# A change to a kernel

A Trainium2 kernel in Tile. Each change is traced through the code before it is run; then its result is given, and at the end why.

## The inputs

From the reference program:

~~~python
D_MODEL = 1024
BATCH = 1
SEQ = 1024
DEPTH = 1
N_MEM = 256
MIX_WIDTH = D_MODEL
POOL_WIDTH = MIX_WIDTH // 2
POOL_GROUPS = 4
POOL_GROUP_DIM = POOL_WIDTH // POOL_GROUPS
POOL_WINDOWS = (2, 4, 8, 16)
GLA_VALUE_WIDTH = MIX_WIDTH - POOL_WIDTH
GLA_KEY_WIDTH = GLA_VALUE_WIDTH // 2
GLA_HEADS = 4
GLA_DK = GLA_KEY_WIDTH // GLA_HEADS
GLA_DV = GLA_VALUE_WIDTH // GLA_HEADS
GLA_GATE_RANK = 16
GLA_GATE_NORMALIZER = 16.0
GLA_CHUNK = 64
OFF_Q = POOL_WIDTH
OFF_K = OFF_Q + GLA_KEY_WIDTH
OFF_V = OFF_K + GLA_KEY_WIDTH
OFF_G = OFF_V + GLA_VALUE_WIDTH
OFF_R = OFF_G + GLA_GATE_RANK
IN_PROJ_WIDTH = OFF_R + GLA_VALUE_WIDTH
XATTN_HEADS = 4
XATTN_HEAD_DIM = D_MODEL // XATTN_HEADS
D_FF = 2816
CONV_WIDTH = 3
EPS = 1e-6
kernel_name = 'hybrid_pool_gla_memxattn_convffn'
_drawn_inputs = setup_inputs
def setup_inputs(seed: int = 0) -> dict:
    key = jax.random.key(seed)
    ks = jax.random.split(key, 24)
    f32 = jnp.float32
    L = DEPTH
    def nrm(k, shape, scale):
        return jax.random.normal(k, shape, f32) * scale
    def gain(k, shape):
        return 1.0 + 0.05 * jax.random.normal(k, shape, f32)
    return {
        'x': jax.random.normal(ks[0], (BATCH, SEQ, D_MODEL), f32),
        'mem': jax.random.normal(ks[1], (BATCH, N_MEM, D_MODEL), f32),
        'norm_mix_w': gain(ks[2], (L, D_MODEL)),
        'w_in': nrm(ks[3], (L, D_MODEL, IN_PROJ_WIDTH), D_MODEL ** -0.5),
        'pool_w': nrm(ks[4], (L, POOL_GROUPS, POOL_GROUP_DIM, POOL_GROUP_DIM), POOL_GROUP_DIM ** -0.5),
        'pool_scale': 0.5 + 0.05 * jax.random.normal(ks[5], (L, POOL_WIDTH), f32),
        'gk_w2': nrm(ks[6], (L, GLA_GATE_RANK, GLA_KEY_WIDTH), GLA_GATE_RANK ** -0.5),
        'gk_b': nrm(ks[7], (L, GLA_KEY_WIDTH), 0.1),
        'gla_norm_w': gain(ks[8], (L, GLA_DV)),
        'w_out': nrm(ks[9], (L, MIX_WIDTH, D_MODEL), MIX_WIDTH ** -0.5),
        'norm_xattn_w': gain(ks[10], (L, D_MODEL)),
        'norm_mem_w': gain(ks[11], (L, D_MODEL)),
        'xattn_wq': nrm(ks[12], (L, D_MODEL, D_MODEL), D_MODEL ** -0.5),
        'xattn_wkv': nrm(ks[13], (L, D_MODEL, 2 * D_MODEL), D_MODEL ** -0.5),
        'xattn_wo': nrm(ks[14], (L, D_MODEL, D_MODEL), D_MODEL ** -0.5),
        'norm_ffn_w': gain(ks[15], (L, D_MODEL)),
        'ffn_w_up': nrm(ks[16], (L, D_MODEL, 2 * D_FF), D_MODEL ** -0.5),
        'ffn_conv_w': nrm(ks[17], (L, CONV_WIDTH, 2 * D_FF), CONV_WIDTH ** -0.5),
        'ffn_conv_b': nrm(ks[18], (L, 2 * D_FF), 0.01),
        'ffn_w_down': nrm(ks[19], (L, D_FF, D_MODEL), D_FF ** -0.5),
        'norm_final_w': gain(ks[20], (D_MODEL,)),
    }
def setup_inputs(seed=0):
    import zlib
    import numpy as np
    out = dict(_drawn_inputs(seed))
    spreads = {}
    factors = {'gk_b': 3.033,
     'norm_xattn_w': 8.0,
     'norm_mem_w': 7.453,
     'ffn_conv_b': 48.639,
     'norm_ffn_w': 8.0}
    for name, (base, spread) in spreads.items():
        noise = np.random.default_rng([zlib.crc32(name.encode()), seed]).standard_normal(out[name].shape)
        drawn = base * np.exp(spread * noise) if base else spread * noise
        out[name] = __import__('jax').numpy.asarray(drawn.astype(out[name].dtype))
    for name, factor in factors.items():
        out[name] = (out[name] * factor).astype(out[name].dtype)
    return out
~~~

## The kernel

This version passes the check below. Parts that the changes do not touch are left out, as marked.

~~~python
from contextlib import ExitStack
import concourse.bass as bass
import concourse.tile as tile
from concourse import mybir
from concourse.masks import make_identity
from concourse._compat import with_exitstack
F32 = mybir.dt.float32
F32R = mybir.dt.float32r
AF = mybir.ActivationFunctionType
ALU = mybir.AluOpType
AX = mybir.AxisListType
PSUM = bass.MemoryType.PSUM
P = 128
T = 1024
D = 1024
KT = D // P
TB = 512
NB = T // TB
M = 256
DFF = 2816
NF = DFF // P
EPS = 1e-6
WINDOWS = (2, 4, 8, 16)
HALO = 16
HK = KT // 2
OFF_Q, OFF_K, OFF_V, OFF_R = 512, 768, 1024, 1552
class Pair:
    def __init__(self, hi, lo):
        self.hi, self.lo = hi, lo
    def __getitem__(self, idx):
        return Pair(self.hi[idx], self.lo[idx])
@with_exitstack
def hybrid_layer(ctx: ExitStack, tc: tile.TileContext, x, mem, norm_mix_w, w_in, pool_w, pool_scale,
# ... lines 34 to 36 left out
    const = ctx.enter_context(tc.tile_pool(name="const", bufs=1))
    big = ctx.enter_context(tc.tile_pool(name="big", bufs=40))
    wts = ctx.enter_context(tc.tile_pool(name="wts", bufs=4))
    tmp = ctx.enter_context(tc.tile_pool(name="tmp", bufs=6))
    small = ctx.enter_context(tc.tile_pool(name="small", bufs=8))
    first = ExitStack()
    mixc = first.enter_context(tc.tile_pool(name="mixc", bufs=1))
    psA = ctx.enter_context(tc.tile_pool(name="psA", bufs=5, space=PSUM))
    psB = ctx.enter_context(tc.tile_pool(name="psB", bufs=3, space=PSUM))
    pin = tc.keep_in_program_order
    uid = [0]
    turn = [0]
    def nm(s):
        uid[0] += 1
        return f"{s}{uid[0]}"
    def f4(*shape):
        return big.tile([P, *shape], F32, tag="big", name=nm("f"))
    def r4(*shape):
        return big.tile([P, *shape], F32R, tag="big", name=nm("r"))
    def t2(n=528):
        return tmp.tile([P, n], F32, tag="tmp", name=nm("t"))
    def sc(n):
        return small.tile([P, n], F32, tag="small", name=nm("s"))
    def bankA():
        return psA.tile([P, 512], F32, tag="psA", name=nm("pa"))
    def bankB():
        return psB.tile([P, 512], F32, tag="psB", name=nm("pb"))
    def bankU():
        turn[0] += 1
        return (bankA if turn[0] % 8 in (0, 1, 5, 6, 7) else bankB)()
    def mm3(ps, l, r, start, stop):
        nc.tensor.matmul(ps, l.hi, r.hi, start=start, stop=False)
        nc.tensor.matmul(ps, l.hi, r.lo, start=False, stop=False)
        nc.tensor.matmul(ps, l.lo, r.hi, start=False, stop=stop)
    def split(dst, src, scale=None):
        if scale is None:
            nc.scalar.activation(dst.hi, src, AF.Copy)
            nc.vector.tensor_tensor(dst.lo, src, dst.hi.bitcast(F32), ALU.subtract)
        else:
            nc.scalar.activation(dst.hi, src, AF.Copy, scale=scale)
            nc.vector.scalar_tensor_tensor(dst.lo, src, scale, dst.hi.bitcast(F32), ALU.mult, ALU.subtract)
    def cols(src, c0):
        return chunk((src[:, c0:c0 + P].rearrange("(k p) c -> p k c", p=P), KT, P))
    def rows(src, k0, nk, c0, n, roomy=False):
        return chunk((src[k0 * P:(k0 + nk) * P, c0:c0 + n].rearrange("(k p) c -> p k c", p=P), nk, n), roomy)
    def wunit(src, a, b, roomy=False):
        if roomy:
            t = r4(2, a, b)
            w = Pair(t[:, 0], t[:, 1])
        else:
            w = Pair(wts.tile([P, a, b], F32R, tag="whi", name=nm("wh")),
                     wts.tile([P, a, b], F32R, tag="wlo", name=nm("wl")))
        ia = nc.scalar.activation(w.hi, src, AF.Copy)
        ib = nc.vector.tensor_tensor(w.lo, src, w.hi.bitcast(F32), ALU.subtract)
        if starting:
            pin(ia)
            pin(ib)
        return w
    def chunk(spec, lasting=False):
        src, a, b, roomy = *spec, early[0]
        raw = []
        def issue():
            if not raw:
                raw.append(f4(a, b) if roomy else wts.tile([P, a, b], F32, tag="wraw", bufs=2, name=nm("wr")))
                dma(raw[0], src)
        if roomy:
            issues.append(issue)
        def unit(half):
            issue()
            return wunit(raw[0][:, half * (a // 2):(half + 1) * (a // 2), :], a // 2, b, lasting)
        return [lambda: unit(0), lambda: unit(1)]
    early, issues = [False], []
    class Stream:
        AHEAD = 2
        def __init__(self):
            self.make, self.units, self.pos = [], [], 0
        def load(self, upto):
            while len(self.units) < min(upto, len(self.make)):
                self.units.append(self.make[len(self.units)]())
        def take(self, ahead=AHEAD):
            self.load(self.pos + 1 + ahead)
            w, self.units[self.pos] = self.units[self.pos], None
            self.pos += 1
            return w
    ws = Stream()
    starting, pinned = [True], [True]
    class Job:
        def __init__(self, specs, gen):
            self.specs, self.gen, self.done, self.open, self.limit = specs, gen, False, False, None
    plan = []
    def job(specs, gen):
        j = Job(specs, gen)
        for c in specs:
            ws.make.extend(c)
        plan.append(j)
        return j
    def step():
        if not plan or not plan[0].open:
            return None
        j = plan[0]
        if j.limit is not None:
            if j.limit == 0:
                return None
            j.limit -= 1
        if not hasattr(j.gen, "__next__"):
            j.gen = j.gen()
        for cost in j.gen:
            return cost
        j.done = True
        plan.pop(0)
        return 0.0
    def fill(us):
        while us > 0:
            c = step()
            if c is None:
                return
            us -= c
    def finish(j):
        while not j.done:
            plan[0].open, plan[0].limit = True, None
            step()
    def weave(chain):
        for us in chain:
            fill(us)
    def proj_feat(ps, h, n=TB):
        for k in range(KT):
            if k % 4 == 0:
                w = ws.take()
            mm3(ps, w[:, k % 4, :], h.k(k), k == 0, k == KT - 1)
            yield n * 3 / 2400
    def proj_tok(banks, feat, nk, step_k, n):
        for kc in range(0, nk, step_k // 2):
            w = ws.take()
            for i, ps in enumerate(banks):
                for kk in range(step_k // 2):
                    a = feat.k(kc + kk)
                    mm3(ps, a[:, i * P:(i + 1) * P], w[:, kk, :], kc + kk == 0, kc + kk == nk - 1)
                    yield n * 3 / 2400
    class Feat:
        def __init__(self, n, nk=KT):
            self.per = 1024 // n
            self.hi = [r4(self.per, n) for _ in range(nk // self.per)]
            self.lo = [r4(self.per, n) for _ in range(nk // self.per)]
        def k(self, k):
            return Pair(self.hi[k // self.per][:, k % self.per, :], self.lo[k // self.per][:, k % self.per, :])
        def slot(self, k):
            return Pair(self.hi[k // self.per], self.lo[k // self.per])
        def put(self, k0, nk, c0, n, src, scale=None):
            for j in range(0, nk, self.per):
                m = min(self.per, nk)
                t, o = (k0 + j) // self.per, (k0 + j) % self.per
                split(Pair(self.hi[t][:, o:o + m, c0:c0 + n], self.lo[t][:, o:o + m, c0:c0 + n]),
                      src[:, j:j + m, :], scale)
    class Parts:
        def __init__(self, n, *parts):
            self.n, self.parts = n, list(parts)
        def k(self, k):
            return self.parts[k // self.n].k(k % self.n)
        def slot(self, k):
            return self.parts[k // self.n].slot(k % self.n)
        def put(self, k0, nk, *a):
            self.parts[k0 // self.n].put(k0 % self.n, nk, *a)
    ident = const.tile([P, P], F32, name="ident")
    make_identity(nc, ident)
    halfneg = const.tile([P, 4], F32, name="halfneg")
    nc.gpsimd.memset(halfneg, -0.5)
    def dma(dst, src):
        ins = nc.sync.dma_start(out=dst, in_=src)
        if starting or pinned:
            pin(ins)
    def bcast_row(src, q=nc.gpsimd):
        w = f4(D)
        ins = q.dma_start(out=w, in_=src.partition_broadcast(P))
        if starting:
            pin(ins)
        return w
    def load_x(t):
        xt = f4(D)
        dma(xt, x[t * P:(t + 1) * P, :])
        return xt
    def inv_rms(xt, junk):
        ss, rs = sc(1), sc(1)
        nc.scalar.activation(junk, xt, AF.Square, accum_out=ss)
        nc.gpsimd.tensor_scalar(ss, ss, 1.0 / D, EPS, ALU.mult, ALU.add)
        nc.gpsimd.tensor_tensor(rs, ss, halfneg[:, 0:1], ALU.pow)
        return rs
    def normed(xt, wb):
        y = f4(D)
        nc.vector.scalar_tensor_tensor(y, xt, inv_rms(xt, y), wb, ALU.mult, ALU.mult)
        return y
    def put_T(xn, feat, c0):
        pss = []
        for q in range(2):
            ps = bankB()
            for j in range(4):
                nc.tensor.transpose(ps[:, j * P:(j + 1) * P], xn[:, (4 * q + j) * P:(4 * q + j + 1) * P], ident)
            pss.append(ps.rearrange("p (k c) -> p k c", k=4))
            feat.put(4 * q, 4, c0, P, pss[q])
        return pss
    def norm_feat(tiles, wb, feat, lead=6.0):
        ahead = normed(tiles[0](), wb)
        yield lead
        for i in range(len(tiles)):
            xn = ahead
            if i + 1 < len(tiles):
                ahead = normed(tiles[i + 1](), wb)
            put_T(xn, feat, i * P)
            yield 5.0
    hmix = [None, None]
    vv, gl, kf, qf, rr, mixs = ([None, None] for _ in range(6))
    def vg_job(b):
        def gen():
            v = vv[b] = [f4(2, 512), f4(2, 512)]
            g = gl[b] = t2(64).rearrange("p (t c) -> p t c", t=4)
            for half in range(2):
                banks = [bankA() for _ in range(4)]
                yield from proj_tok([ps[:, 0:264] for ps in banks], hmix[b], KT, 4, 264)
                for i, ps in enumerate(banks):
                    vt = v[i // 2][:, i % 2, :]
                    if half == 0:
                        nc.scalar.activation(vt[:, 0:264], ps[:, 0:264], AF.Copy)
                    else:
                        nc.vector.tensor_copy(g[:, i, :], ps[:, 248:264])
                        nc.scalar.activation(vt[:, 264:512], ps[:, 0:248], AF.Copy)
        return job([rows(w_in, kc, 4, OFF_V + half * 264, 264) for half in range(2) for kc in (0, 4)], gen)
    def feat_job(src, c0, nf, h, evac, n=TB):
        def gen():
            for f in range(nf):
                ps = bankA()
                yield from proj_feat(ps[:, 0:n], h(), n)
                evac(f, ps[:, 0:n])
        return job([cols(src, c0 + f * P) for f in range(nf)], gen)
    def kq_job(b, off, dst):
        def evac(f, ps):
            if f == 0:
                dst[b] = f4(2, TB)
            nc.scalar.activation(dst[b][:, f, :], ps, AF.Copy)
        return feat_job(w_in, off, 2, lambda: hmix[b], evac)
    def r_job(b):
        def evac(f, ps):
            if f == 0:
                rr[b] = [f4(2, TB), f4(2, TB)]
            nc.scalar.activation(rr[b][f // 2][:, f % 2, :], ps, AF.Copy)
        return feat_job(w_in, OFF_R, 4, lambda: hmix[b], evac)
    def pool_mm(b, g, pooled):
        ps = bankB()
        nc.tensor.matmul(ps, poolw[:, g, :], pooled[:, 0:TB], start=True, stop=True)
        split(mixs[b].k(g), ps, pscale(g))
    def pool_job(b):
        def gen():
            pend = None
            for g, w in enumerate(WINDOWS):
                ps = bankA()
                yield from proj_feat(ps, hmix[b])
                pt = t2()
                nc.vector.tensor_copy(pt[:, 0:HALO], phalo[:, g, :])
                nc.scalar.activation(pt[:, HALO:], ps, AF.Copy)
                if b + 1 < NB:
                    nc.vector.tensor_copy(phalo[:, g, :], pt[:, TB:])
                s, o = pt, 0
                for j in range(g + 1):
                    d = 1 << j
                    o += d
                    s2 = t2()
                    nc.vector.tensor_tensor(s2[:, o:], s[:, o:], s[:, o - d:TB + HALO - d], ALU.add)
                    s = s2
                pooled = s2 = t2()
                nc.vector.scalar_tensor_tensor(pooled[:, 0:TB], s[:, HALO:], 1.0 / w, pt[:, HALO:], ALU.mult,
                                               ALU.subtract)
                if b == 0:
                    nc.vector.tensor_tensor(pooled[:, 0:w], s[:, HALO:HALO + w], invcnt[:, 0:w], ALU.mult)
                    nc.vector.tensor_tensor(pooled[:, 0:w], pooled[:, 0:w], pt[:, HALO:HALO + w], ALU.subtract)
                if pend:
                    pool_mm(*pend)
                    yield 0.9
                pend = (b, g, pooled)
            pool_mm(*pend)
        return job([cols(w_in, g * P) for g in range(4)], gen)
    xres = [None] * 8
    tiles = [0]
    def tile_job(src, feat, b, c0):
        def gen():
            us = [ws.take(0) for _ in range(8)]
            tiles[0] = 0
            for i in range(4):
                for h in range(2):
                    ps = bankA()
                    for k in range(KT):
                        mm3(ps[:, 0:256], feat().k(k)[:, i * P:(i + 1) * P], us[4 * h + k // 2][:, k % 2, :],
                            k == 0, k == KT - 1)
                        yield 0.32
                    xr = xres[4 * b + i][:, c0 + h * 256:c0 + (h + 1) * 256]
                    nc.vector.tensor_tensor(xr, ps[:, 0:256], xr, ALU.add)
                tiles[0] = i + 1
        return job([rows(src, kc, 4, c0 + h * 256, 256, h == 1) for h in range(2) for kc in (0, 4)], gen)
    def tok_job(src, feat, b, c0, n, reload=False):
        sk = 1024 // n
        def gen():
            banks = [bankA() for _ in range(4)]
            yield from proj_tok([ps[:, 0:n] for ps in banks], feat(), KT, sk, n)
            if reload:
                for i in range(4):
                    xres[4 * b + i] = load_x(4 * b + i)
            for i in range(4):
                xr = xres[4 * b + i][:, c0:c0 + n]
                nc.vector.tensor_tensor(xr, banks[i][:, 0:n], xr, ALU.add)
        return job([rows(src, kc, sk, c0, n) for kc in range(0, KT, sk)], gen)
    att = {}
    def kmem_evac(f, ps):
        if f == 0:
            att["K"] = Feat(M)
        att["K"].put(f, 1, 0, M, ps.unsqueeze(1))
    def vmem_gen():
        V = att["V"] = [Pair(r4(D), r4(D)) for _ in range(2)]
        for half in range(2):
            banks = [bankA() for _ in range(2)]
            yield from proj_tok(banks, att["m"], KT, 2, 512)
            for i in range(2):
                split(V[i][:, half * 512:(half + 1) * 512], banks[i])
    hx, oo = [None, None], [None, None]
    def q_job(b, hd):
        def evac(f, ps):
            if f == 0:
                att["q", b, hd] = Feat(TB, 2)
            att["q", b, hd].put(f, 1, 0, TB, ps.unsqueeze(1), 0.0625)
        return feat_job(wq, hd * 256, 2, lambda: hx[b], evac)
    J = {}
# ... lines 364 to 373 left out
        for c0 in (0, 512):
# ... lines 375 to 382 left out
    def allow(*keys):
        for k in keys:
            J[k].open = True
    def load_m(i):
        mt = f4(D)
        dma(mt, mem[i * P:(i + 1) * P, :])
        return mt
# ... lines 390 to 395 left out
    for half in range(2):
# ... lines 397 to 400 left out
        rs = inv_rms(xt, y)
        for half in range(2):
# ... lines 403 to 417 left out
    tm = mixc.tile([P, 130], F32, name="tm")
# ... lines 419 to 427 left out
    invcnt = mixc.tile([P, 16], F32, name="invcnt")
    for t in range(16):
        pin(nc.gpsimd.memset(invcnt[:, t:t + 1], 1.0 / (t + 1)))
    glT = mixc.tile([17, TB], F32, name="glT")
    pin(nc.gpsimd.memset(glT, 1.0))
    qbd = mixc.tile([P, 2, 2, P], F32, name="qbd")
    pin(nc.gpsimd.memset(qbd, 0.0))
    state = mixc.tile([P, 2, P], F32, name="state")
    phalo = mixc.tile([P, 4, HALO], F32, name="phalo")
# ... lines 437 to 444 left out
    gkw = mixc.tile([17, 256], F32, name="gkw")
    pin(nc.sync.dma_start(out=gkw[0:16, :], in_=gk_w2))
    pin(nc.sync.dma_start(out=gkw[16:17, :], in_=gk_b.rearrange("(o c) -> o c", o=1)))
    poolw = mixc.tile([P, 4, P], F32, name="poolw")
    pin(nc.sync.dma_start(out=poolw, in_=pool_w.rearrange("g c d -> c g d")))
    vec = const.tile([P, 181], F32, name="vec")
    def make_vec():
        ps = bankB()
        nc.tensor.transpose(ps[:, 0:88], rows_a[0:88, :], ident[0:88, 0:88])
        nc.tensor.transpose(ps[:, 88:181], rows_b[0:93, :], ident[0:93, 0:93])
        nc.vector.tensor_copy(vec, ps[:, 0:181])
    def cw(j, f):
        return vec[:, j * 44 + f:j * 44 + f + 1]
    def cb(f):
        return vec[:, 132 + f:133 + f]
    def pscale(g):
        return vec[:, 176 + g:177 + g]
    gnw = vec[:, 180:181]
    def gla(b):
        lg = f4(4, 256)
        ps = bankB()
# ... lines 466 to 478 left out
        for ps, a in zs:
            nc.scalar.activation(a, a, AF.Exp, scale=-1.0)
        for ps, a in zs:
            nc.scalar.activation(a, a, AF.Ln, bias=1.0)
        for j, (ps, a) in enumerate(zs):
# ... lines 484 to 488 left out
        for c in range(4):
# ... lines 490 to 559 left out
            nc.vector.tensor_tensor(on3, po3, rs.unsqueeze(2).broadcast_to([P, 4, P]), ALU.mult)
            def close(on3=on3, c=c, cs=cs):
                finish(J["r", b])
                if c == 0:
                    for t in rr[b]:
                        nc.scalar.activation(t, t, AF.Silu)
                ps = bankB()
                for h in range(4):
                    nc.tensor.transpose(ps[:, h * P:(h + 1) * P], on3[:, h, :], ident)
                ps3 = ps.rearrange("p (h e) -> p h e", h=4)
                m = t2(512).rearrange("p (h e) -> p h e", h=4)
                for j in range(2):
                    nc.vector.scalar_tensor_tensor(m[:, 2 * j:2 * j + 2, :], ps3[:, 2 * j:2 * j + 2, :], gnw,
                                                   rr[b][j][:, :, cs], ALU.mult, ALU.mult)
                mixs[b].put(4, 4, c * P, P, m)
# ... lines 575 to 665 left out
    H3 = [Feat(TB)]
# ... lines 667 to 669 left out
    TT = {}
    def whole(feat, k0, c0):
        r = t2(512).rearrange("p (k c) -> p k c", k=HK)
        for j in (0, 2):
            h = feat.slot(k0 + j)[:, :, c0:c0 + P]
            pin(nc.gpsimd.tensor_tensor(r[:, j:j + 2, :], h.hi.bitcast(F32), h.lo.bitcast(F32), ALU.add))
        return r
    def less(dst, a, b):
        nc.vector.tensor_tensor(dst, a, b, ALU.subtract)
    def sums(i, b12=None, b22=None, b11=None, b21=None):
        c0 = i * P
        b11 = b11 or whole(H3[0], 0, c0)
        less(b11, b12 or whole(H3[1], 0, c0), b11)
        TT[1].put(0, HK, c0, P, b11)
        t = whole(H3[1], HK, c0) if b22 is None else t2(512).rearrange("p (k c) -> p k c", k=HK)
        less(t, t if b22 is None else b22, b11)
        TT[2].put(0, HK, c0, P, t)
        b21 = b21 or whole(H3[0], HK, c0)
        less(b21, b21, t)
        TT[4].put(0, HK, c0, P, b21)
    def sums3(i):
        c0 = i * P
        b12, b22 = whole(H3[1], 0, c0), whole(H3[1], HK, c0)
        less(b22, b22, b12)
        TT[3].put(0, HK, c0, P, b22)
    plan[0].open = True
# ... lines 696 to 702 left out
    finish(J["wo", 1, 512])
    first.close()
    wsum = ctx.enter_context(tc.tile_pool(name="wsum", bufs=2))
    def s2():
        return wsum.tile([P, 512], F32, tag="wsum", name=nm("ws"))
    late = []
    NPLAIN = 2
    FP = 2
    gs = {}
    raws = [1]
    def conv(ps, f, halo, keep):
        if keep:
            h = sc(2)
            nc.vector.tensor_copy(h, ps[:, TB - 2:TB])
        c = t2(512)
        nc.scalar.activation(c, ps, AF.Identity, bias=cb(f), scale=cw(2, f))
        nc.vector.scalar_tensor_tensor(c[:, 1:], ps[:, 0:TB - 1], cw(1, f), c[:, 1:], ALU.mult, ALU.add)
        nc.vector.scalar_tensor_tensor(c[:, 2:], ps[:, 0:TB - 2], cw(0, f), c[:, 2:], ALU.mult, ALU.add)
        if halo is not None:
            nc.vector.scalar_tensor_tensor(c[:, 0:1], halo[:, 1:2], cw(1, f), c[:, 0:1], ALU.mult, ALU.add)
            nc.vector.scalar_tensor_tensor(c[:, 0:2], halo, cw(0, f), c[:, 0:2], ALU.mult, ALU.add)
        return (c, h) if keep else (c, None)
    def swiglu(f, b, cg, cv):
        nc.scalar.activation(cg, cg, AF.Silu)
        nc.vector.tensor_tensor(cg, cg, cv, ALU.mult)
        g = r4(2, TB)
        gs[f, b] = Pair(g[:, 0, :], g[:, 1, :])
        split(gs[f, b], cg)
    def up_plain(f):
        def gen():
            u, halo, c = {}, {}, {}
            order = [(i, b) for i in range(2) for b in range(NB)]
            if f == 0:
                order = [(i, b) for b in range(NB) for i in range(2)]
            for i, b in order:
                if b == 0:
                    u[i] = [ws.take(0), ws.take(0 if f == 0 else ws.AHEAD)]
                ps = bankA() if f == 0 else bankU()
                for k in range(KT):
                    mm3(ps, u[i][k // HK][:, k % HK, :], H3[b].k(k), k == 0, k == KT - 1)
                    yield 0.65
                def close(i=i, b=b, ps=ps):
                    c[i, b], halo[i] = conv(ps, i * NF + f, halo.get(i), b == 0)
                    if (1 - i, b) in c:
                        swiglu(f, b, c[0, b], c[1, b])
                if f == 0:
                    late.append(close)
                else:
                    close()
        return job([cols(w_up, (off + f) * P) for off in (0, NF)], gen)
    def strassen_units(f):
        st = {}
        def raw(i):
            raws[0] += 1
            pool, tag, bufs = (wsum, "wraw3", 1) if raws[0] % 3 == 0 else (wts, "wraw", 2)
            t = pool.tile([P, KT, P], F32, tag=tag, bufs=bufs, name=nm("wr"))
            c0 = (i * NF + f) * P
            dma(t, w_up[:, c0:c0 + P].rearrange("(k p) c -> p k c", p=P))
            return t[:, 0:HK, :], t[:, HK:KT, :]
        def v4():
            return s2().rearrange("p (k c) -> p k c", k=HK)
        def a11():
            st[11], st[12] = raw(0)
            return wunit(st[11], HK, P)
        def n2():
            st[21], st[22] = raw(1)
            st[1], st[2] = v4(), v4()
            nc.gpsimd.tensor_tensor(st[1], st[21], st[22], ALU.add)
            nc.gpsimd.tensor_tensor(st[2], st[1], st[11], ALU.subtract)
            return wunit(st[2], HK, P)
        def n3():
            st[3] = v4()
            nc.gpsimd.tensor_tensor(st[3], st[11], st[21], ALU.subtract)
            return wunit(st[3], HK, P)
        def n4():
            nc.gpsimd.tensor_tensor(st[2], st[12], st[2], ALU.subtract)
            return wunit(st[2], HK, P)
        return [a11, n2, lambda: wunit(st[12], HK, P), lambda: wunit(st[1], HK, P), n3, n4,
                lambda: wunit(st[22], HK, P)]
    def up_strassen(f, between=None):
        fg, fv = f, NF + f
        def gen():
            def product(B):
                w, ps = ws.take(), bankU()
                for k in range(HK):
                    mm3(ps, w[:, k, :], B(k), k == 0, k == HK - 1)
                    yield 0.65
                return ps
            def add(dst, ps, other):
                nc.vector.tensor_tensor(dst, ps, other, ALU.add)
            ps = yield from product(lambda k: H3[0].k(k))
            g0, u = t2(512), t2(512)
            nc.scalar.activation(g0, ps, AF.Copy)
            ps = yield from product(lambda k: TT[2].k(k))
            add(u, ps, g0)
            ps = yield from product(lambda k: H3[0].k(HK + k))
            add(g0, ps, g0)
            cg0, hg = conv(g0, fg, None, True)
            if between:
                yield from between[1]()
            ps = yield from product(lambda k: TT[1].k(k))
            g1 = t2(512)
            add(g1, ps, u)
            ps = yield from product(lambda k: TT[3].k(k))
            v1 = t2(512)
            add(v1, ps, g1)
            add(u, ps, u)
            ps = yield from product(lambda k: H3[1].k(HK + k))
            add(g1, ps, g1)
            cg1, _ = conv(g1, fg, hg, False)
            ps = yield from product(lambda k: TT[4].k(k))
            add(u, ps, u)
            cv0, hv = conv(u, fv, None, True)
            swiglu(f, 0, cg0, cv0)
            cv1, _ = conv(v1, fv, hv, False)
            swiglu(f, 1, cg1, cv1)
        units = strassen_units(f)
        if between:
            return job([units[:3], *between[0], units[3:]], gen)
        return job([units], gen)
    def down_mm(ps, f0, t, us):
        for i, u in enumerate(us):
            g = gs[f0 + i, t // 4]
            mm3(ps, g[:, (t % 4) * P:(t % 4 + 1) * P], u[:, 0, :], i == 0, i == len(us) - 1)
            yield 0.65
    def down_norm():
        wb, y7, sq7 = bcast_row(norm_final_w), f4(D), sc(2)
        u = [ws.take(0) for _ in range(8)]
        for t in range(8):
            for half in range(2):
                hs = slice(half * 512, (half + 1) * 512)
                ps = bankU()
                yield from down_mm(ps, NF - 2 * FP, t, [u[j + 2 * half] for j in (0, 1, 4, 5)])
                xr = xres[t][:, hs]
                nc.vector.tensor_tensor(xr, ps, xr, ALU.add)
                if t == 7:
                    nc.scalar.activation(y7[:, hs], xr, AF.Square, scale=1.0 / 32, accum_out=sq7[:, half:half + 1])
                    nc.vector.tensor_tensor(xr, xr, wb[:, hs], ALU.mult)
            if t < 7:
                nc.sync.dma_start(out=out[t * P:(t + 1) * P, :], in_=normed(xres[t], wb))
        ss, rs = sc(1), sc(1)
        nc.gpsimd.tensor_scalar(ss, sq7[:, 0:1], sq7[:, 1:2], EPS, ALU.add, ALU.add)
        nc.gpsimd.tensor_tensor(rs, ss, halfneg[:, 0:1], ALU.pow)
        nc.vector.tensor_scalar(y7[:, 0:512], xres[7][:, 0:512], rs, None, ALU.mult)
        nc.scalar.activation(y7[:, 512:], xres[7][:, 512:], AF.Copy, scale=rs)
        for q, hs in ((nc.sync, slice(0, 512)), (nc.scalar, slice(512, D))):
            q.dma_start(out=out[7 * P:, hs], in_=y7[:, hs])
    def down(part):
        def gen():
            for half in range(2):
                u = [ws.take(0), ws.take()]
                for t in range(8):
                    ps = bankU()
                    yield from down_mm(ps, part * FP, t, u)
                    xr = xres[t][:, half * 512:(half + 1) * 512]
                    nc.vector.tensor_tensor(xr, ps, xr, ALU.add)
        return [rows(w_down, part * FP, FP, half * 512, 512) for half in range(2)], gen
    plain = [up_plain(f) for f in range(NPLAIN)]
    up_strassen(2, down(0))
    up_strassen(3)
    for part in range(1, NF // FP - 2):
        up_strassen(2 * part + 2)
        job(*down(part))
        up_strassen(2 * part + 3)
    for f in range(NF - 2, NF):
        up_strassen(f)
    job([rows(w_down, k0, FP, half * 512, 512, k0 == NF - FP) for k0 in (NF - 2 * FP, NF - FP) for half in range(2)],
        down_norm)
    ws.load(ws.pos + 4)
    plain[0].open = True
    fill(6.0)
    for i in (1, 2, 4):
        TT[i] = Feat(TB, HK)
    b2 = put_T(xn, H3[1], 3 * P)
    for i in range(3):
        sums(i, None, None, *(b1[i] if i < len(b1) else ()))
    sums(3, *b2)
    finish(plain[0])
    ws.load(ws.pos + 4)
    TT[3] = Feat(TB, HK)
    for i in range(4):
        sums3(i)
    for f in late:
        f()
    finish(plain[1])
    for j in list(plan):
        finish(j)
_INS = ["x", "mem", "norm_mix_w", "w_in", "pool_w", "pool_scale", "gk_w2", "gk_b", "gla_norm_w", "w_out",
        "norm_xattn_w", "norm_mem_w", "xattn_wq", "xattn_wkv", "xattn_wo", "norm_ffn_w", "ffn_w_up",
        "ffn_conv_w", "ffn_conv_b", "ffn_w_down", "norm_final_w"]
def kernel(**inputs):
# ... lines 894 to 898 left out
    for name in _INS:
# ... lines 900 to 903 left out
        args.append(nc.dram_tensor(f"in_{name}_dram", a.shape, mybir.dt.from_np(a.dtype), kind="ExternalInput").ap())
    args.append(nc.dram_tensor("out_0_dram", (T, D), F32, kind="ExternalOutput").ap())
# ... lines 906 to 910 left out
~~~

## The check

Each version is built for the chip and then run in the instruction-level simulator with its race detector on. The run must end, and the outputs must be finite and agree with the reference within bounds. A version can fail by a data race, a semaphore race, a deadlock, NaN or inf, wrong values, a read of memory that it has not written, or a refusal by the build. The simulator fills memory that was never written with NaN and refuses most reads of bytes that still belong to an earlier tile. Tile gives a tile its slot at its first write; tiles of one tag take their slots in the order in which the code first writes them, while other ready work may be reordered; a deadlock over slots is found when the kernel is built.

## Change 1, to the kernel above

~~~diff
--- before.py
+++ after.py
@@ -668,6 +668,12 @@
     finish(J["wo", 1, 0])
     H3.append(Parts(HK, Feat(TB, HK), Feat(TB, HK)))
     TT = {}
+    dram = ctx.enter_context(tc.tile_pool(name="dram", bufs=1, space=bass.MemoryType.DRAM))
+    XS = [dram.tile([P, D], F32, name=f"xd{t}", tag=f"xd{t}") for t in range(8)]
+    def spill(t):
+        dma(XS[t], xres[t])
+    for t in range(4):
+        spill(t)
     def whole(feat, k0, c0):
         r = t2(512).rearrange("p (k c) -> p k c", k=HK)
         for j in (0, 2):
@@ -679,19 +685,22 @@
     def sums(i, b12=None, b22=None, b11=None, b21=None):
         c0 = i * P
         b11 = b11 or whole(H3[0], 0, c0)
-        less(b11, b12 or whole(H3[1], 0, c0), b11)
+        u = t2(512).rearrange("p (k c) -> p k c", k=HK) if b12 is not None else None
+        if u is None:
+            u = b12 = whole(H3[1], 0, c0)
+        else:
+            nc.scalar.activation(u, b12, AF.Copy)
+        less(b11, u, b11)
         TT[1].put(0, HK, c0, P, b11)
         t = whole(H3[1], HK, c0) if b22 is None else t2(512).rearrange("p (k c) -> p k c", k=HK)
-        less(t, t if b22 is None else b22, b11)
+        b22 = t if b22 is None else b22
+        less(u, b22, u)
+        TT[3].put(0, HK, c0, P, u)
+        less(t, b22, b11)
         TT[2].put(0, HK, c0, P, t)
         b21 = b21 or whole(H3[0], HK, c0)
         less(b21, b21, t)
         TT[4].put(0, HK, c0, P, b21)
-    def sums3(i):
-        c0 = i * P
-        b12, b22 = whole(H3[1], 0, c0), whole(H3[1], HK, c0)
-        less(b22, b22, b12)
-        TT[3].put(0, HK, c0, P, b22)
     plan[0].open = True
     b1 = [[whole(H3[0], k0, i * P) for k0 in (0, HK)] for i in range(2)]
     for i in range(4):
@@ -700,193 +709,273 @@
         if i:
             put_T(xn, H3[1], (i - 1) * P)
         xn = normed(xres[4 + i], wb_f)
+        spill(4 + i)
     finish(J["wo", 1, 512])
     first.close()
-    wsum = ctx.enter_context(tc.tile_pool(name="wsum", bufs=2))
+    upp = ExitStack()
+    wsum = upp.enter_context(tc.tile_pool(name="wsum", bufs=2))
     def s2():
         return wsum.tile([P, 512], F32, tag="wsum", name=nm("ws"))
-    late = []
-    NPLAIN = 2
-    FP = 2
-    gs = {}
+    NPRE = 3
+    KH = NF // 2
     raws = [1]
-    def conv(ps, f, halo, keep):
-        if keep:
-            h = sc(2)
-            nc.vector.tensor_copy(h, ps[:, TB - 2:TB])
-        c = t2(512)
-        nc.scalar.activation(c, ps, AF.Identity, bias=cb(f), scale=cw(2, f))
-        nc.vector.scalar_tensor_tensor(c[:, 1:], ps[:, 0:TB - 1], cw(1, f), c[:, 1:], ALU.mult, ALU.add)
-        nc.vector.scalar_tensor_tensor(c[:, 2:], ps[:, 0:TB - 2], cw(0, f), c[:, 2:], ALU.mult, ALU.add)
-        if halo is not None:
-            nc.vector.scalar_tensor_tensor(c[:, 0:1], halo[:, 1:2], cw(1, f), c[:, 0:1], ALU.mult, ALU.add)
-            nc.vector.scalar_tensor_tensor(c[:, 0:2], halo, cw(0, f), c[:, 0:2], ALU.mult, ALU.add)
-        return (c, h) if keep else (c, None)
-    def swiglu(f, b, cg, cv):
-        nc.scalar.activation(cg, cg, AF.Silu)
-        nc.vector.tensor_tensor(cg, cg, cv, ALU.mult)
-        g = r4(2, TB)
-        gs[f, b] = Pair(g[:, 0, :], g[:, 1, :])
-        split(gs[f, b], cg)
-    def up_plain(f):
-        def gen():
-            u, halo, c = {}, {}, {}
-            order = [(i, b) for i in range(2) for b in range(NB)]
-            if f == 0:
-                order = [(i, b) for b in range(NB) for i in range(2)]
-            for i, b in order:
-                if b == 0:
-                    u[i] = [ws.take(0), ws.take(0 if f == 0 else ws.AHEAD)]
-                ps = bankA() if f == 0 else bankU()
-                for k in range(KT):
-                    mm3(ps, u[i][k // HK][:, k % HK, :], H3[b].k(k), k == 0, k == KT - 1)
-                    yield 0.65
-                def close(i=i, b=b, ps=ps):
-                    c[i, b], halo[i] = conv(ps, i * NF + f, halo.get(i), b == 0)
-                    if (1 - i, b) in c:
-                        swiglu(f, b, c[0, b], c[1, b])
-                if f == 0:
-                    late.append(close)
-                else:
-                    close()
-        return job([cols(w_up, (off + f) * P) for off in (0, NF)], gen)
-    def strassen_units(f):
+    G = [dram.tile([P, 2, TB], F32, name=f"gd{f}", tag=f"gd{f}") for f in range(NF)]
+    def add(dst, a, b):
+        nc.vector.tensor_tensor(dst, a, b, ALU.add)
+    def padd(dst, a, b):
+        nc.gpsimd.tensor_tensor(dst, a, b, ALU.add)
+    def copy(dst, src):
+        nc.scalar.activation(dst, src, AF.Copy)
+    def mm3c(ps, l, r, start, stop):
+        kw = dict(skip_group_check=True)
+        nc.tensor.matmul(ps, l.hi, r.hi, start=start, stop=False, **kw)
+        nc.tensor.matmul(ps, l.hi, r.lo, start=False, stop=False, **kw)
+        nc.tensor.matmul(ps, l.lo, r.hi, start=False, stop=stop, **kw)
+    def product(ps, B, fresh):
+        w = ws.take()
+        for k in range(HK):
+            mm3c(ps, w[:, k, :], B(k), fresh and k == 0, k == HK - 1)
+            yield 0.7
+    def b11(k):
+        return H3[0].k(k)
+    def b21(k):
+        return H3[0].k(HK + k)
+    def b22(k):
+        return H3[1].k(HK + k)
+    def raw_up(f, i):
+        raws[0] += 1
+        pool, tag, bufs = (wsum, "wraw3", 1) if raws[0] % 3 == 0 else (wts, "wraw", 2)
+        t = pool.tile([P, KT, P], F32, tag=tag, bufs=bufs, name=nm("wr"))
+        c0 = (i * NF + f) * P
+        dma(t, w_up[:, c0:c0 + P].rearrange("(k p) c -> p k c", p=P))
+        return t[:, 0:HK, :], t[:, HK:KT, :]
+    def up_units(f, part):
         st = {}
-        def raw(i):
-            raws[0] += 1
-            pool, tag, bufs = (wsum, "wraw3", 1) if raws[0] % 3 == 0 else (wts, "wraw", 2)
-            t = pool.tile([P, KT, P], F32, tag=tag, bufs=bufs, name=nm("wr"))
-            c0 = (i * NF + f) * P
-            dma(t, w_up[:, c0:c0 + P].rearrange("(k p) c -> p k c", p=P))
-            return t[:, 0:HK, :], t[:, HK:KT, :]
         def v4():
             return s2().rearrange("p (k c) -> p k c", k=HK)
-        def a11():
-            st[11], st[12] = raw(0)
+        def u1():
+            st[11], st[12] = raw_up(f, 0)
             return wunit(st[11], HK, P)
-        def n2():
-            st[21], st[22] = raw(1)
+        def u6():
+            if 11 not in st:
+                st[11], st[12] = raw_up(f, 0)
+            st[21], st[22] = raw_up(f, 1)
             st[1], st[2] = v4(), v4()
-            nc.gpsimd.tensor_tensor(st[1], st[21], st[22], ALU.add)
+            padd(st[1], st[21], st[22])
             nc.gpsimd.tensor_tensor(st[2], st[1], st[11], ALU.subtract)
             return wunit(st[2], HK, P)
-        def n3():
+        def u7():
             st[3] = v4()
             nc.gpsimd.tensor_tensor(st[3], st[11], st[21], ALU.subtract)
             return wunit(st[3], HK, P)
-        def n4():
+        def u3():
             nc.gpsimd.tensor_tensor(st[2], st[12], st[2], ALU.subtract)
             return wunit(st[2], HK, P)
-        return [a11, n2, lambda: wunit(st[12], HK, P), lambda: wunit(st[1], HK, P), n3, n4,
-                lambda: wunit(st[22], HK, P)]
-    def up_strassen(f, between=None):
-        fg, fv = f, NF + f
+        head = [u1, lambda: wunit(st[12], HK, P)]
+        tail = [u6, lambda: wunit(st[1], HK, P), u7, u3, lambda: wunit(st[22], HK, P)]
+        return {"pre": head, "post": tail, "all": head + tail}[part]
+    begun = {}
+    def up_pre(f):
         def gen():
-            def product(B):
-                w, ps = ws.take(), bankU()
-                for k in range(HK):
-                    mm3(ps, w[:, k, :], B(k), k == 0, k == HK - 1)
-                    yield 0.65
-                return ps
-            def add(dst, ps, other):
-                nc.vector.tensor_tensor(dst, ps, other, ALU.add)
-            ps = yield from product(lambda k: H3[0].k(k))
-            g0, u = t2(512), t2(512)
-            nc.scalar.activation(g0, ps, AF.Copy)
-            ps = yield from product(lambda k: TT[2].k(k))
-            add(u, ps, g0)
-            ps = yield from product(lambda k: H3[0].k(HK + k))
-            add(g0, ps, g0)
-            cg0, hg = conv(g0, fg, None, True)
-            if between:
-                yield from between[1]()
-            ps = yield from product(lambda k: TT[1].k(k))
-            g1 = t2(512)
-            add(g1, ps, u)
-            ps = yield from product(lambda k: TT[3].k(k))
-            v1 = t2(512)
-            add(v1, ps, g1)
-            add(u, ps, u)
-            ps = yield from product(lambda k: H3[1].k(HK + k))
-            add(g1, ps, g1)
-            cg1, _ = conv(g1, fg, hg, False)
-            ps = yield from product(lambda k: TT[4].k(k))
-            add(u, ps, u)
-            cv0, hv = conv(u, fv, None, True)
-            swiglu(f, 0, cg0, cv0)
-            cv1, _ = conv(v1, fv, hv, False)
-            swiglu(f, 1, cg1, cv1)
-        units = strassen_units(f)
-        if between:
-            return job([units[:3], *between[0], units[3:]], gen)
-        return job([units], gen)
-    def down_mm(ps, f0, t, us):
-        for i, u in enumerate(us):
-            g = gs[f0 + i, t // 4]
-            mm3(ps, g[:, (t % 4) * P:(t % 4 + 1) * P], u[:, 0, :], i == 0, i == len(us) - 1)
-            yield 0.65
-    def down_norm():
-        wb, y7, sq7 = bcast_row(norm_final_w), f4(D), sc(2)
-        u = [ws.take(0) for _ in range(8)]
-        for t in range(8):
-            for half in range(2):
-                hs = slice(half * 512, (half + 1) * 512)
-                ps = bankU()
-                yield from down_mm(ps, NF - 2 * FP, t, [u[j + 2 * half] for j in (0, 1, 4, 5)])
-                xr = xres[t][:, hs]
-                nc.vector.tensor_tensor(xr, ps, xr, ALU.add)
-                if t == 7:
-                    nc.scalar.activation(y7[:, hs], xr, AF.Square, scale=1.0 / 32, accum_out=sq7[:, half:half + 1])
-                    nc.vector.tensor_tensor(xr, xr, wb[:, hs], ALU.mult)
-            if t < 7:
-                nc.sync.dma_start(out=out[t * P:(t + 1) * P, :], in_=normed(xres[t], wb))
-        ss, rs = sc(1), sc(1)
-        nc.gpsimd.tensor_scalar(ss, sq7[:, 0:1], sq7[:, 1:2], EPS, ALU.add, ALU.add)
-        nc.gpsimd.tensor_tensor(rs, ss, halfneg[:, 0:1], ALU.pow)
-        nc.vector.tensor_scalar(y7[:, 0:512], xres[7][:, 0:512], rs, None, ALU.mult)
-        nc.scalar.activation(y7[:, 512:], xres[7][:, 512:], AF.Copy, scale=rs)
-        for q, hs in ((nc.sync, slice(0, 512)), (nc.scalar, slice(512, D))):
-            q.dma_start(out=out[7 * P:, hs], in_=y7[:, hs])
-    def down(part):
+            ps = bankU()
+            yield from product(ps, b11, True)
+            sa, ug = f4(2, TB), f4(2, TB)
+            copy(sa[:, 0, :], ps)
+            yield from product(ps, b21, False)
+            copy(ug[:, 0, :], ps)
+            begun[f] = sa, ug
+        return job([up_units(f, "pre")], gen)
+    def conv(u, f):
+        c = f4(2, TB)
+        u, v = (t.rearrange("p b t -> p (b t)") for t in (u, c))
+        nc.scalar.activation(v, u, AF.Identity, bias=cb(f), scale=cw(2, f))
+        nc.vector.scalar_tensor_tensor(v[:, 1:], u[:, 0:T - 1], cw(1, f), v[:, 1:], ALU.mult, ALU.add)
+        nc.vector.scalar_tensor_tensor(v[:, 2:], u[:, 0:T - 2], cw(0, f), v[:, 2:], ALU.mult, ALU.add)
+        return c
+    def up(f):
+        pre = f < NPRE
         def gen():
-            for half in range(2):
-                u = [ws.take(0), ws.take()]
-                for t in range(8):
-                    ps = bankU()
-                    yield from down_mm(ps, part * FP, t, u)
-                    xr = xres[t][:, half * 512:(half + 1) * 512]
-                    nc.vector.tensor_tensor(xr, ps, xr, ALU.add)
-        return [rows(w_down, part * FP, FP, half * 512, 512) for half in range(2)], gen
-    plain = [up_plain(f) for f in range(NPLAIN)]
-    up_strassen(2, down(0))
-    up_strassen(3)
-    for part in range(1, NF // FP - 2):
-        up_strassen(2 * part + 2)
-        job(*down(part))
-        up_strassen(2 * part + 3)
-    for f in range(NF - 2, NF):
-        up_strassen(f)
-    job([rows(w_down, k0, FP, half * 512, 512, k0 == NF - FP) for k0 in (NF - 2 * FP, NF - FP) for half in range(2)],
-        down_norm)
+            x = bankU()
+            if pre:
+                sa, ug = begun.pop(f)
+            else:
+                yield from product(x, b11, True)
+                sa, ug = f4(2, TB), f4(2, TB)
+                copy(sa[:, 0, :], x)
+                z = bankU()
+                yield from product(z, b21, True)
+                add(ug[:, 0, :], z, sa[:, 0, :])
+            def out(dst):
+                if pre:
+                    add(dst, x, sa[:, 0, :])
+                else:
+                    copy(dst, x)
+            yield from product(x, lambda k: TT[2].k(k), pre)
+            out(sa[:, 1, :])
+            y = bankU()
+            yield from product(y, lambda k: TT[1].k(k), True)
+            sb, uv = f4(2, TB), f4(2, TB)
+            copy(sb[:, 1, :], y)
+            yield from product(x, lambda k: TT[3].k(k), False)
+            out(sb[:, 0, :])
+            padd(uv[:, 1, :], sb[:, 0, :], sb[:, 1, :])
+            yield from product(y, b22, False)
+            add(ug[:, 1, :], y, sa[:, 1, :])
+            cg = conv(ug, f)
+            yield from product(x, lambda k: TT[4].k(k), False)
+            out(uv[:, 0, :])
+            cv = conv(uv, NF + f)
+            nc.scalar.activation(cg, cg, AF.Silu)
+            nc.vector.tensor_tensor(cg, cg, cv, ALU.mult)
+            dma(G[f], cg)
+        return job([up_units(f, "post" if pre else "all")], gen)
+    def down():
+        R = [None] * 8
+        a1, a2, xs = [None] * KH, [None] * KH, [None] * KH
+        wd = w_down.rearrange("(h k p) c -> k p h c", h=2, p=P)
+        def wpair(k, c0):
+            t = wts.tile([P, 2, 512], F32, tag="wraw", bufs=2, name=nm("wr"))
+            dma(t, wd[k, :, :, c0:c0 + 512])
+            return t[:, 0, :], t[:, 1, :]
+        def wrow(k, h):
+            t = wts.tile([P, 2, 512], F32, tag="wraw", bufs=2, name=nm("wr"))
+            dma(t, wd[k, :, h, :].rearrange("p (a c) -> p a c", a=2))
+            return t[:, 0, :], t[:, 1, :]
+        def unit(src):
+            w = Pair(wts.tile([P, 512], F32R, tag="whi", name=nm("wh")),
+                     wts.tile([P, 512], F32R, tag="wlo", name=nm("wl")))
+            split(w, src)
+            return w
+        def half():
+            return dsum.tile([P, 512], F32, tag="dsum", name=nm("ds"))
+        def psub(dst, a, b):
+            nc.gpsimd.tensor_tensor(dst, a, b, ALU.subtract)
+        def load(k):
+            a1[k], a2[k] = f4(2, TB), f4(2, TB)
+            dma(a1[k], G[k])
+            dma(a2[k], G[KH + k])
+        def banks():
+            return [bankU() for _ in range(4)]
+        def run(ps, a, b, fresh, k):
+            for t in range(4):
+                mm3c(ps[t], a[:, t * P:(t + 1) * P], b, fresh and k == 0, k == KH - 1)
+                yield 0.7
+        def units12(k):
+            load(k)
+            b11, b21 = wpair(k, 0)
+            yield unit(a1[k][:, 0, :]), unit(b11)
+            yield unit(a2[k][:, 0, :]), unit(b21)
+        def units65(k):
+            g1, g2 = a1[k], a2[k]
+            b11, b12 = wrow(k, 0)
+            b22 = wpair22(k)
+            x = xs[k // 2][:, k % 2, :] if k % 2 else None
+            if x is None:
+                xs[k // 2] = f4(2, TB)
+                x = xs[k // 2][:, 0, :]
+            padd(x, g1[:, 1, :], g2[:, 1, :])
+            less(g1[:, 1, :], g1[:, 0, :], g1[:, 1, :])
+            less(g1[:, 0, :], x, g1[:, 0, :])
+            t1, t2_ = half(), half()
+            psub(t1, b12, b11)
+            psub(t2_, b22, t1)
+            yield unit(g1[:, 0, :]), unit(t2_)
+            yield unit(x), unit(t1)
+        def wpair22(k):
+            t = half()
+            dma(t, wd[k, :, 1, 512:1024])
+            return t
+        def units3(k):
+            g1, g2 = a1[k], a2[k]
+            less(g2[:, 0, :], g2[:, 0, :], g1[:, 0, :])
+            yield unit(g2[:, 0, :]), unit(wpair22(k))
+        def units7(k):
+            g1 = a1[k]
+            b12, b22 = wpair(k, 512)
+            psub(g1[:, 0, :], b22, b12)
+            yield unit(g1[:, 1, :]), unit(g1[:, 0, :])
+        def units4(k):
+            g1, g2 = a1[k], a2[k]
+            b11, b21 = wpair(k, 0)
+            t = half()
+            psub(t, b21, b11)
+            psub(t, t, g1[:, 0, :])
+            yield unit(g2[:, 1, :]), unit(t)
+        feed = (u for us in (units12, units65, units3, units7, units4) for k in range(KH) for u in us(k))
+        ready = []
+        def take():
+            while len(ready) < 2:
+                ready.append(next(feed, None))
+            return ready.pop(0)
+        def gen():
+            wb = bcast_row(norm_final_w)
+            X, Z = banks(), banks()
+            for k in range(KH):
+                yield from run(X, *take(), True, k)
+                yield from run(Z, *take(), True, k)
+            for t in range(8):
+                R[t] = f4(D)
+                dma(R[t], XS[t])
+            s1 = []
+            for t in range(4):
+                s1.append(t2(512))
+                copy(s1[t], X[t])
+                add(R[t][:, 0:512], Z[t], R[t][:, 0:512])
+                padd(R[t][:, 0:512], s1[t], R[t][:, 0:512])
+            turn[0] += 4
+            Y = banks()
+            for k in range(KH):
+                yield from run(X, *take(), False, k)
+                yield from run(Y, *take(), True, k)
+            for t in range(4):
+                s = t2(512)
+                copy(s, X[t])
+                padd(R[t][:, 512:], s, R[t][:, 512:])
+                s = t2(512)
+                copy(s, Y[t])
+                padd(R[4 + t][:, 512:], s, R[4 + t][:, 512:])
+            for k in range(KH):
+                yield from run(Y, *take(), False, k)
+            for t in range(4):
+                add(R[t][:, 512:], Y[t], R[t][:, 512:])
+                nc.sync.dma_start(out=out[t * P:(t + 1) * P, :], in_=normed(R[t], wb))
+            for k in range(KH):
+                yield from run(X, *take(), False, k)
+            for t in range(4):
+                s = t2(512)
+                copy(s, X[t])
+                padd(R[4 + t][:, 512:], s, R[4 + t][:, 512:])
+            for k in range(KH):
+                yield from run(X, *take(), False, k)
+            for t in range(4):
+                r = R[4 + t]
+                add(r[:, 0:512], X[t], r[:, 0:512])
+                nc.sync.dma_start(out=out[(4 + t) * P:(5 + t) * P, :], in_=normed(r, wb))
+        return gen
+    for f in range(NPRE):
+        up_pre(f)
+    for f in range(NF):
+        up(f)
+    def fill_pre(us):
+        while us > 0 and len(plan) > NF:
+            plan[0].open = True
+            us -= step()
     ws.load(ws.pos + 4)
-    plain[0].open = True
-    fill(6.0)
-    for i in (1, 2, 4):
+    fill_pre(6.0)
+    for i in (1, 2, 3, 4):
         TT[i] = Feat(TB, HK)
     b2 = put_T(xn, H3[1], 3 * P)
     for i in range(3):
         sums(i, None, None, *(b1[i] if i < len(b1) else ()))
+        fill_pre(3.0)
     sums(3, *b2)
-    finish(plain[0])
-    ws.load(ws.pos + 4)
-    TT[3] = Feat(TB, HK)
-    for i in range(4):
-        sums3(i)
-    for f in late:
-        f()
-    finish(plain[1])
+    fill_pre(100.0)
     for j in list(plan):
         finish(j)
+    upp.close()
+    dsum = ctx.enter_context(tc.tile_pool(name="dsum", bufs=4))
+    J["down"] = job([], down())
+    finish(J["down"])
 _INS = ["x", "mem", "norm_mix_w", "w_in", "pool_w", "pool_scale", "gk_w2", "gk_b", "gla_norm_w", "w_out",
         "norm_xattn_w", "norm_mem_w", "xattn_wq", "xattn_wkv", "xattn_wo", "norm_ffn_w", "ffn_w_up",
         "ffn_conv_w", "ffn_conv_b", "ffn_w_down", "norm_final_w"]
~~~

### Trace

1. Hunks in order.
   - Hunk 1: DRAM pool `dram`, eight tiles `xd{t}`, `spill(t)`, called for t = 0..3.
   - Hunk 2: `sums` now also writes `TT[3]` through a `tmp` tile `u`; `sums3` is gone.
   - Hunk 3: `spill(4 + i)`; `wsum` moves to `upp`. The plain up jobs and the `gs` slots go. `up_pre`/`up` accumulate in PSUM by `mm3c`, store to DRAM `G[f]`, and a Strassen `down` runs at the end over `wraw`, `whi`/`wlo`, `dsum`, `big` and 8 PSUM banks.
   - Tail: `fill_pre` drives the pre jobs, then `upp.close()`, pool `dsum`, and the job `down`.

2. Spills. `dma(XS[t], xres[t])` reads 0..3 after `finish(J["wo", 1, 0])`, when H3[0] is already in use, so block 0 should be final. For 4..7 it follows `normed(xres[4 + i], wb_f)`, which needs the same final values. The loop's middle lines appear partly in the diff context. The only readers of XS are `dma(R[t], XS[t])`, on tiles Tile tracks. Shapes are [P, D] both sides.

3. `sums` values. `less(b11, u, b11)` gives b12-b11; `less(u, b22, u)` gives b22-b12, the old TT[3]; `less(t, b22, b11)` gives TT[2]. For i = 3, b12 and b22 are PSUM views: the ScalarE copy is legal, and each Vector subtraction has at most one PSUM input.

4. Does `tmp` (6 slots) hold in `sums(0)`? Live: b1[0] two, b1[1] two, `u`, then `t` = `whole(...)`: six. The pre jobs between use `f4`, not `t2`. `sums(1)` needs 4, `sums(2)` 4, `sums(3)` 4. It fits with none spare.

5. PSUM B during `sums`. `b2` holds two of three psB slots until `sums(3)`. Each pre job uses one bank and releases it by its own two copies, so a B turn takes the third slot. No later tile is needed to free it.

6. Unit counts. Pre: two products, `head` has 2. Post: TT2, TT1, TT3, b22, TT4 against u6, st[1], u7, u3, st[22]: 5 and 5. All: 7 and 7. The pairings equal the old ones (a11-b11, a12-b21, n2-TT2 and so on).

7. `up` algebra, f = 3: x = P1, z = P2, ug0 = P2+P1. x += P6, sa1 = P1+P6. y = P5, sb1 = P5. x += P7, sb0 = P1+P6+P7, uv1 = sb0+sb1. y += P3, ug1 = y+sa1. x += P4, uv0 = x. These equal the old g0, g1, v1, u. For f = 0 x starts at P6 with `fresh` = pre = True, and `out` adds sa0 = P1. In `up_pre` the bank is copied after b11 and then accumulates b21: ug0 = P1+P2. Good.

8. Does continuing with start=False after a stop and a read work? The Trainium skill's PSUM page says `last_mm` clears nothing, the bits stay set until the next `first_mm` on that bank, and a synchronised mid-group read is allowed. Each bank holds one tile, so no foreign `first_mm` comes in. `skip_group_check=True` addresses the group check.

9. `conv` over 1024 tokens: contiguous [p, (b t)], so v[:, 1:] and v[:, 2:] cross the block edge as the halo did. `cb(NF + f)` peaks at 43, in range. `u` and `v` come from a generator whose tuple is evaluated before rebinding.

10. `big` (40 slots) in the up phase. H3[0] 8, H3[1] 8, four TT of 4 = 16: 32. Three pre jobs hold sa, ug: 38. In `up(0)`, sb makes 39, uv 40. `padd(uv[:, 1, :], sb..)` is sb's last read, so 39; `cg` makes 40. Then ug goes (39), `out(uv[:, 0, :])` ends sa (38), cv makes 39. Are xres tiles still in there? They have no reader after spill and norm, and xn's last reader is `put_T(xn, H3[1], 3 * P)`, before TT's first write. Peak 40 of 40, no cycle.

11. Raw and work tiles. Raw counts 2, 3, 4...: two live at most, and two neighbours are never both `wraw3`. st[1], st[2] fill `wsum`; st[3] comes after st[1]'s last read. `whi`: at most 4 after `ws.load(ws.pos + 4)`, then 3. Fits.

12. `fill_pre` stops at `len(plan) > NF`: 25 jobs to 22. `step()` returns a cost or 0.0 because the head is opened, never None.

13. `down` operands. G[k] is A11/A21 (two token blocks), G[KH + k] A12/A22. `wd[k]` is [p, h, c], h choosing rows k or 11+k. `wpair(k, 0)` = B11, B21; `wrow(k, 0)` = B11, B12.
    - Phase 1: X = A11·B11, Z = A12·B21; C11 = X+Z.
    - Phase 2: x = S1, g1_1 = A11-A21 = S3 (before g1_0 changes), g1_0 = S1-A11 = S2; t1 = T1, t2_ = T2. X = U2, Y = P5. R[t] right += U2, R[4+t] right += P5.
    - Phase 3: g2_0 = A12-S2 = S4; Y = P5+P3; C12 = U2+P5+P3.
    - Phase 4: T3 overwrites g1_0, whose last reader was units3; X = U3; C22 = U3+P5.
    - Phase 5: t = B21-B11-T3, so X = U3-P4 = C21.
    Every quadrant is right.

14. Does lookahead spoil data? `take` keeps one pair ahead, and `feed` is one sequence, so units65(0) starts only after units12(10) has split its sources. Phase pair counts are 22, 22, 11, 11, 11, matching the takes. The final `next(feed, None)` None is never run.

15. Down slots. Two pairs make 4 whi, 4 wlo of 4. `dsum`: b22, t1, t2_ = 3 of 4. `wraw` at most 2 live. `big`: 22 for A, 8 for R, wb, one xs, a normed tile: about 33. `dsum` is 4 × 2 KiB = 8 KiB, just what `wsum` had (4 + 4 KiB).

16. Down banks. X and Z take eight consecutive turns, five A and three B. `turn[0] += 4` gives Y the residues of Z, whose readers `add(R[t][:, 0:512], Z[t], ..)` precede. X stays live in the other four. If slots were taken by strict rotation, Y could land on X's slot; the scheduler takes a free slot, so this closes.

17. Engines: each `padd` and `psub` has SBUF operands only; X, Y, Z are read by `copy` and `add` (ScalarE, VectorE). GpSimd never meets PSUM. Names: `out` inside `up` is local to that gen; `down` sees the kernel's `out`. The DRAM round trip G[f] is a Tile-tracked write then read.

18. Weighing. No fault was found. The riskiest access is the `cg` slot in `up(0)`, at 40 of 40, closed by `padd(uv[:, 1, :], sb[:, 0, :], sb[:, 1, :])` having ended sb. What remains is the unprinted middle and the builder's treatment of DRAM tiles. A pass is expected.

Verdict before the run: it passes the check (chance of passing: 80 in 100).

### Result

The version passed the check.

## Why change 1 passed

A near version deadlocked:

~~~text
DeadlockException: Deadlock detected!
Tile pb1958_10158 (needed by I-10231, InstMatmult from kernel.py::723) is waiting for a slot of tag 'psB' of pool 'psB' (bufs=3); all of that tag's slots are held by pb1816_9611, pb1817_9612, pb1957_10157.
Tile wh1991_10252 (needed by I-10254, InstActivation from kernel.py::73) is waiting for a slot of tag 'whi' of pool 'wts' (bufs=4); all of that tag's slots are held by wh1970_10181, wh1972_10185, wh1982_10208, wh1984_10212.
Tile ds2002_10300 (needed by I-10302, InstTensorTensor from kernel.py::844) is waiting for a slot of tag 'dsum' of pool 'dsum' (bufs=4); all of that tag's slots are held by ds1989_10248, ds1990_10249, ds2000_10294, ds2001_10299.
[cut]
~~~

From that version to this one (the hunks that bear on the fault; 9 others are left out):

~~~diff
--- before.py
+++ after.py
@@ -891,21 +901,17 @@
             psub(t, b21, b11)
             psub(t, t, g1[:, 0, :])
-            return unit(g2[:, 1, :]), unit(t)
-        feed = [lambda k=k, u=u: u(k) for u in (units12, units65, units3, units7, units4) for k in range(KH)]
+            yield unit(g2[:, 1, :]), unit(t)
+        feed = (u for us in (units12, units65, units3, units7, units4) for k in range(KH) for u in us(k))
         ready = []
-        pos = [0]
-        def take(ahead):
-            while len(ready) < min(len(feed), pos[0] + 1 + ahead):
-                ready.append(feed[len(ready)]())
-            u, ready[pos[0]] = ready[pos[0]], None
-            pos[0] += 1
-            return u
+        def take():
+            while len(ready) < 2:
+                ready.append(next(feed, None))
+            return ready.pop(0)
         def gen():
             wb = bcast_row(norm_final_w)
             X, Z = banks(), banks()
             for k in range(KH):
-                a, b, c, d = take(0 if k == KH - 1 else 1)
-                yield from run(X, a, b, True, k)
-                yield from run(Z, c, d, True, k)
+                yield from run(X, *take(), True, k)
+                yield from run(Z, *take(), True, k)
             for t in range(8):
                 R[t] = f4(D)
@@ -917,9 +923,9 @@
                 add(R[t][:, 0:512], Z[t], R[t][:, 0:512])
                 padd(R[t][:, 0:512], s1[t], R[t][:, 0:512])
+            turn[0] += 4
             Y = banks()
             for k in range(KH):
-                a, b, c, d = take(1)
-                yield from run(X, a, b, False, k)
-                yield from run(Y, c, d, True, k)
+                yield from run(X, *take(), False, k)
+                yield from run(Y, *take(), True, k)
             for t in range(4):
                 s = t2(512)
~~~

`psB` has 3 slots and `psA` 5, and `bankU` fixes the pool by `turn[0] % 8`. X and Z take eight turns in a row: 5 A, 3 B. X stays live through phase 4 and into phase 5, so Y can use only what Z gave back.

Without `turn[0] += 4`, Y repeats X's residues. If X has 2 B banks, Z has 1 and Y asks for 2 with 1 free. If X has 1 B and 3 A, Y asks for 3 A with 2 free. If X has 3 B banks, Y asks for 3 with none free; if X has 4 A, Y asks for 4 with 1 free. In no case can it fit.

The near version shows the first case. `pb1816` and `pb1817` are held (likely X's), `pb1957` (likely Y's first B bank) took the third slot, and `pb1958` waits at a matmul. The waits for `wh1991` and `ds2002` are likely behind that blocked matmul; the changed unit handling was not run alone.

With `turn[0] += 4`, Y repeats Z's residues, and Z is read first by `add(R[t][:, 0:512], Z[t], R[t][:, 0:512])`. The counts match for any starting turn. The rule, a slot only from the tile's own tag, comes from the message and the code.

On a chip. No chip run of this version is shown, and a pass in the simulator leaves that open.

The trace in hindsight. The forecast was right. Step 16 decided it with "gives Y the residues of Z". Its closing words, "the scheduler takes a free slot, so this closes", are true only on top of those matching residues and would not close it alone: the near version had the same scheduler and deadlocked, because a free `psA` slot cannot serve `psB`.

Step 10 is false in "H3[1] 8" and "Peak 40 of 40". After `sums`, `up` reads only `H3[1].k(HK + k)`, so 4 slots of H3[1] are live. That gives 28 + 6 + 2 = 36 in `up(0)`. Step 18 is false in "at 40 of 40"; Y's banks are a place with none spare. The pass settles the doubt over the DRAM tiles and the unprinted middle in the simulator only.

To carry over. When accumulators stay live across phases and a turn counter picks between two PSUM pools, count the slots each new group asks of each pool against those the dead group returned, not the total of free banks.
